# A change to a kernel

A Trainium2 kernel in raw Bass. Each change is traced through the code before it is run; then its result is given, and at the end why.

## The inputs

From the reference program:

~~~python
D_MODEL = 1024
BATCH = 1
SEQ = 256
DEPTH = 2
CHUNK = 64
POOL_WIDTH = D_MODEL // 4
POOL_WINDOWS = (2, 4, 8, 16)
POOL_GROUPS = len(POOL_WINDOWS)
POOL_GROUP_DIM = POOL_WIDTH // POOL_GROUPS
CONV_WIDTH = D_MODEL // 4
CONV_KERNEL = 31
ATTN_HEADS = 8
HEAD_DIM = 64
ATTN_WIDTH = ATTN_HEADS * HEAD_DIM
N_BRANCH = 3
Q_BLOCK = 128
D_FF = 2816
N_EXPERTS = 8
TOP_K = 2
D_FF_EXPERT = 3584
EPS = 1e-6
N_DENSE = (DEPTH + 1) // 2
N_MOE = DEPTH // 2
OFF_POOL = 0
OFF_CONV = OFF_POOL + POOL_WIDTH
OFF_Q = OFF_CONV + 2 * CONV_WIDTH
OFF_K = OFF_Q + ATTN_WIDTH
OFF_V = OFF_K + ATTN_WIDTH
OFF_F = OFF_V + ATTN_WIDTH
OFF_G = OFF_F + ATTN_HEADS
IN_COLS = OFF_G + N_BRANCH * D_MODEL
kernel_name = "hybrid_pool_conv_fox_moe_trunk"
_drawn_inputs = setup_inputs
def setup_inputs(seed: int = 0) -> dict:
    key = jax.random.key(seed)
    ks = jax.random.split(key, 32)
    L, D = DEPTH, D_MODEL
    nrm = lambda k, shape, fan_in: jax.random.normal(k, shape, jnp.float32) * (fan_in ** -0.5)
    gain = lambda k, shape: 1.0 + 0.05 * jax.random.normal(k, shape, jnp.float32)
    small = lambda k, shape: 0.02 * jax.random.normal(k, shape, jnp.float32)
    return {
        "x": jax.random.normal(ks[0], (BATCH, SEQ, D), jnp.float32),
        "g_mix": gain(ks[1], (L, D)),
        "w_in": nrm(ks[2], (L, D, IN_COLS), D),
        "b_gate": small(ks[3], (L, N_BRANCH * D)),
        "b_forget": jax.random.uniform(ks[4], (L, ATTN_HEADS), jnp.float32, 1.0, 6.0),
        "pool_w": nrm(ks[5], (L, POOL_GROUPS, POOL_GROUP_DIM, POOL_GROUP_DIM), POOL_GROUP_DIM),
        "pool_scale": gain(ks[6], (L, POOL_WIDTH)),
        "conv_w": nrm(ks[7], (L, CONV_KERNEL, CONV_WIDTH), CONV_KERNEL),
        "conv_b": small(ks[8], (L, CONV_WIDTH)),
        "conv_ln_g": gain(ks[9], (L, CONV_WIDTH)),
        "conv_ln_b": small(ks[10], (L, CONV_WIDTH)),
        "q_norm_g": gain(ks[11], (L, HEAD_DIM)),
        "k_norm_g": gain(ks[12], (L, HEAD_DIM)),
        "w_br_pool": nrm(ks[13], (L, POOL_WIDTH, D), POOL_WIDTH),
        "w_br_conv": nrm(ks[14], (L, CONV_WIDTH, D), CONV_WIDTH),
        "w_br_attn": nrm(ks[15], (L, ATTN_WIDTH, D), ATTN_WIDTH),
        "w_out": nrm(ks[16], (L, D, D), D),
        "g_ffn": gain(ks[17], (L, D)),
        "ffn_w1": nrm(ks[18], (N_DENSE, D, D_FF), D),
        "ffn_w3": nrm(ks[19], (N_DENSE, D, D_FF), D),
        "ffn_w2": nrm(ks[20], (N_DENSE, D_FF, D), D_FF),
        "router_w": nrm(ks[21], (N_MOE, D, N_EXPERTS), D),
        "exp_w1": nrm(ks[22], (N_MOE, N_EXPERTS, D, D_FF_EXPERT), D),
        "exp_w3": nrm(ks[23], (N_MOE, N_EXPERTS, D, D_FF_EXPERT), D),
        "exp_w2": nrm(ks[24], (N_MOE, N_EXPERTS, D_FF_EXPERT, D), D_FF_EXPERT),
    }
def setup_inputs(seed=0):
    import zlib
    import numpy as np
    out = dict(_drawn_inputs(seed))
    spreads = {}
    factors = {'b_gate': 2.678, 'conv_ln_b': 2.748, 'k_norm_g': 3.007}
    for name, (base, spread) in spreads.items():
        noise = np.random.default_rng([zlib.crc32(name.encode()), seed]).standard_normal(out[name].shape)
        drawn = base * np.exp(spread * noise) if base else spread * noise
        out[name] = __import__('jax').numpy.asarray(drawn.astype(out[name].dtype))
    for name, factor in factors.items():
        out[name] = (out[name] * factor).astype(out[name].dtype)
    return out
~~~

## The kernel

This version passes the check below. Parts that the changes do not touch are left out, as marked.

~~~python
from contextlib import ExitStack
import numpy as np
import concourse.bass as bass
from concourse import mybir
F32 = mybir.dt.float32
F32R = mybir.dt.float32r
I32 = mybir.dt.int32
U32 = mybir.dt.uint32
ALU = mybir.AluOpType
ACT = mybir.ActivationFunctionType
AX_X = mybir.AxisListType.X
P = 128
D = 1024
KC = D // P
S = 256
TT = S // P
DEPTH = 2
HEADS = 8
HD = 64
WINDOWS = (2, 4, 8, 16)
TAPS = 31
PAD = TAPS - 1
CONVC = 2
OFF_POOL, OFF_CONV, OFF_Q, OFF_K, OFF_V, OFF_F, OFF_G = 0, 256, 768, 1280, 1792, 2304, 2312
# ... lines 25 to 32 left out
C_IDENT, C_HALVES, C_UPTO, C_ONES, C_AFTER, C_BEFORE, C_MASK, C_IOTA, C_POOL = range(9)
N_CONST = C_POOL + 3 * len(WINDOWS)
A_GMIX, A_GFFN, A_BGATE, A_PSCALE, A_CONVW, A_CONVB, A_LNG, A_LNB, A_QG, A_KG, A_BF = (
    0, 8, 16, 40, 42, 104, 106, 108, 110, 111, 112)
# ... lines 37 to 43 stand in the diff
EXP_BLOCKS = D_EXP // 512
JOB_PIECES = 6 * EXP_BLOCKS
WIDE = 3
BASE = [0, MIX_PIECES + DENSE_PIECES]
# ... lines 48 to 57 stand in the diff
GATHER_BANKS = (0, 5, 1, 6)
COMBINE_BANKS = (5, 4, 6, 7)
# ... lines 60 to 74 stand in the diff
    out += [(attn[:, :, 512 * i:512 * i + 512], 4) for i in range(2)]
    out += [(wout[:, :, 256 * i:256 * i + 256], KC) for i in range(4)]
    assert len(out) == MIX_PIECES
    return out
def trunk(nc, xt, consts, params, w_in, w_br_pool, w_br_conv, w_br_attn, w_out,
          ffn_w1, ffn_w3, ffn_w2, exp_w1, exp_w3, exp_w2, out):
    with ExitStack() as ctx:
# ... lines 82 to 85 left out
        bank = [ctx.enter_context(nc.psum_tensor(f"bank{i}", [P, 512], F32)) for i in range(8)]
# ... lines 87 to 90 left out
        xT = sb("xT", [P, KC, S])
        hf = sb("h_full", [P, KC, S])
        wfH = sb("wf_high", [P, SMALL], F32R)
        wfL = sb("wf_low", [P, SMALL], F32R)
        hH = sb("h_high", [P, KC, S], F32R)
        hL = sb("h_low", [P, KC, S], F32R)
        cst = sb("cst", [P, N_CONST, P])
        par = sb("par", [P, DEPTH, N_PARAM])
        rt = sb("rt", [P, 512])
        rinv = sb("rinv", [P, 512])
        ones = sb("ones", [P, P])
        misc = sb("misc", [P, 8])
        warm, root2, rtok = misc[:, 0:1], misc[:, 2:4], misc[:, 4:6]
        f8 = rinv[0:8, S:2 * S]
# ... lines 105 to 128 left out
        qk = hf
        xgf = gate[:, 0:8, :]
        qsq = gate[:, 20:24, :].rearrange("p a b -> p (a b)").rearrange("p (u n) -> p u n", u=2)
        pt_ = gate[:, 18:20, :]
        pooled = gate[:, 16:18, :]
        with ExitStack() as dense_:
            def db(name, shape, dt=F32):
                return dense_.enter_context(nc.sbuf_tensor(name, shape, dt))
            zero = db("zero", [P, 512], F32R)
            sl = db("sl", [P, 512])
            gu = db("gu", [P, 512])
# ... lines 140 to 145 stand in the diff
        guE = hf[:, 4:8, :].rearrange("p a b -> p (a b)")
        sb("fill_ht", [P, 16])
# ... lines 148 to 169 left out
        jobs = sb("jobs", [P, 3, TT, 12])
        jobf = sb("jobf", [P, 16])
# ... lines 172 to 179 stand in the diff
            scores max_done exp_done prob_done prob_t prob_t_out pv values_copied two_merged merged merged_high merged_low
            dve_step act_step wf_high wf_low zeros par_in tables ones_set f_raw f_copied d_y
# ... lines 182 to 188 left out
        def C(i, n=1):
            return cst[:, i:i + n, :].rearrange("p a b -> p (a b)")
        def A(l, i, n=1):
            return par[:, l, i:i + n]
        ident = C(C_IDENT)
        def fold(ap, k):
            return ap.rearrange("p (k n) -> p k n", k=k)
        def num(c, r):
            return c if isinstance(r, int) and r == 0 else r * RING + c
        def unit_ready(eng, l, u):
            if UNIT_LAST[u]:
                eng.wait_ge(s["used"], BASE[l] + UNIT_PIECE[u] + 1)
            else:
                eng.wait_ge(s["unit_part"], PARTS * l + UNIT_LAST[:u + 1].count(False))
        def x_ready(eng, nn, m):
            if nn == 0:
                eng.wait_ge(x_in[m], 16)
            elif nn == 2:
                eng.wait_ge(s["d_res"], m + 1)
            else:
                eng.wait_ge(s["unit_used_dve"], len(DVE_UNITS) * (nn // 2) + DVE_UNITS.index(33 + m) + 1)
# ... lines 210 to 213 left out
        def split_high(act, c, r=0):
            act.wait_ge(raw_in[c % RING], 16 * (c // RING + 1) if isinstance(r, int) else r * 16 + 16 * (c // RING + 1))
            nc.scalar.activation(wh[c % RING][:], raw[c % RING][:], ACT.Copy).then_inc(s["high_done"], 1)
        def split_low(dve, c, r=0):
            dve.wait_ge(s["high_done"], num(c + 1, r))
            nc.vector.tensor_tensor(wl[c % RING][:], raw[c % RING][:], wh[c % RING][:].bitcast(F32),
                                    ALU.subtract).then_inc(s["split_done"], 1)
        def take_piece(pe, c, r=0, k=KC):
            pe.wait_ge(s["split_done"], num(c + 1, r))
            return fold(wh[c % RING][:], k), fold(wl[c % RING][:], k)
        def products(pe, dst, terms, start=True, stop=True):
            for i, (lh, ll, rh, rl) in enumerate(terms):
                pe.matmul(dst, lh, rh, start=start and i == 0, stop=False)
                pe.matmul(dst, lh, rl, start=False, stop=False)
                last = pe.matmul(dst, ll, rh, start=False, stop=stop and i == len(terms) - 1)
            return last
# ... lines 230 to 238 stand in the diff
            for l in range(DEPTH):
# ... lines 240 to 245 stand in the diff
                    load_piece(sp, DENSE0 + 1, 0, d3[:, :, 0:S], KC)
                    with sp.Fori(0, (DENSE_BLOCKS - 1) // 2) as i:
                        for u in range(2):
                            c = DENSE0 + 2 + 3 * u
                            at = bass.ds(i * (2 * S) + (u + 1) * S, S)
# ... lines 251 to 287 left out
        def _(pool):
            for l in range(DEPTH):
# ... lines 290 to 293 left out
                for m in range(4):
                    pool.wait_ge(s["unit_used_dve"], len(DVE_UNITS) * l + DVE_UNITS.index(25 + m) + 1)
                    dst = hf[:, 2 * m:2 * m + 2, :]
                    nc.gpsimd.tensor_tensor(dst, dst, gate[:, 8 + 2 * m:8 + 2 * m + 2, :],
                                            ALU.add).then_inc(s["two_merged"], 1)
            pool.wait_ge(s["unit_used_dve"], len(DVE_UNITS) + DVE_UNITS.index(33) + 1)
# ... lines 300 to 305 left out
        def _(act):
            def squares(nn, m):
                if m == 0:
                    nc.scalar.activation(warm, warm, ACT.Sqrt)
# ... lines 310 to 346 stand in the diff
                        g = 2 * (u - P_GATE) + m
                        ins = nc.scalar.activation(gate[:, g, :], bank[UNIT_BANK[u]][:, m * S:m * S + S], ACT.Tanh,
                                                   bias=half[:, g:g + 1], scale=0.5)
                    ins.then_inc(s["unit_used_act"], 1)
                def merged_high(m):
                    act.wait_ge(s["merged"], 4 * l + m + 1)
                    nc.scalar.activation(hH[:, 2 * m:2 * m + 2, :], hf[:, 2 * m:2 * m + 2, :], ACT.Copy,
                                         scale=0.5).then_inc(s["merged_high"], 1)
                for n in range(3, MIX_PIECES):
                    if 16 <= n <= 23:
# ... lines 357 to 360 left out
                        nc.scalar.activation(probT[:], bank[6][:, 0:384], ACT.Copy).then_inc(s["prob_t_out"], 1)
                    if 14 <= n <= 21:
                        h = n - 14
                        act.wait_ge(s["max_done"], 2 * (8 * l + h) + 2)
                        for t, (a, z) in enumerate(((0, 128), (128, 384))):
# ... lines 366 to 371 stand in the diff
                    if n == 13:
                        act.wait_ge(s["pooled_ready"], l + 1)
                        nc.scalar.activation(pooled, fold(bank[3][:], 2), ACT.Copy).then_inc(s["pool_in_ready"], 1)
                    if n == 15:
                        act.wait_ge(s["y_full"], 2 * l + 1)
                        nc.scalar.activation(yH[:, 0:2, :], yf[:], ACT.Copy).then_inc(s["y_high_done"], 1)
                    if n >= 18 and n <= 24 and n % 2 == 0:
# ... lines 379 to 385 stand in the diff
                        act.wait_ge(s["ln_var"], l + 1)
                        nc.scalar.activation(rt[:, 0:S], bank[3][:, S:2 * S], ACT.Sqrt, bias=A(0, A_EPS),
                                             scale=1.0 / 256).then_inc(s["ln_root"], 1)
                    if n == 23:
                        act.wait_ge(s["ln_v"], 2 * l + 2)
# ... lines 391 to 420 stand in the diff
                        gate_out(n - 3)
                    if n >= 17 and n <= 23 and n % 2 == 1:
# ... lines 423 to 426 left out
                        nc.scalar.activation(attn[c % 2], bank[7][:, 0:S], ACT.Copy).then_inc(s["values_copied"], 1)
# ... lines 428 to 430 left out
                if l == 0:
                    squares(1, 0)
                    squares(1, 1)
                    split_high(act, b + MIX_PIECES)
                    squares(1, 2)
                    split_high(act, b + MIX_PIECES + 1)
# ... lines 437 to 443 stand in the diff
                norm(1)
                def block_steps(par_, before, last=False):
                    act.wait_ge(s["used"], before * 3 + (DENSE0 + 2) - last)
                    nc.scalar.activation(sl[:], bank[par_][:], ACT.Silu).then_inc(s["d_silu"], 1)
                    act.wait_ge(s["d_mult"], before + 1)
                    nc.scalar.activation(gH2 if last else gH[:], gu[:], ACT.Copy).then_inc(s["d_high"], 1)
                with act.Fori(0, (DENSE_BLOCKS - 1) // 2) as i:
                    for u in range(2):
# ... lines 452 to 455 left out
                        split_high(act, c + 2, i)
                split_high(act, DENSE0 + DENSE_PIECES - 1)
                block_steps(0, DENSE_BLOCKS - 1, last=True)
# ... lines 459 to 465 stand in the diff
                    ins = nc.scalar.activation(root2[:, t:t + 1], bank[(3, 6)[t]][:, 0:1], ACT.Sqrt, bias=A(0, A_EPS),
                                               scale=1.0 / D)
                ins.then_inc(s["norm_root"], 1)
                act.wait_ge(s["norm_step"], 4)
                for f, (t, half_) in enumerate(GROUPS):
                    act.wait_ge(s["xg_turned"], f + 1)
                    nc.scalar.activation(htH[:, t, 512 * half_:512 * half_ + 512], bank[XG_BANKS[f]][:], ACT.Copy,
                                         scale=rtok[:, t:t + 1]).then_inc(s["ht_high"], 1)
                for f, (t, half_) in enumerate(GROUPS):
                    act.wait_ge(s["x_turned"], f + 1)
                    nc.scalar.activation(xacc[:, t, 512 * half_:512 * half_ + 512], bank[X_BANKS[f]][:],
                                         ACT.Copy).then_inc(s["x_copied"], 1)
                def gather_out(g, count):
                    act.wait_ge(s["m_gather"], count + g + 1)
                    dst = (hgH if g < 2 else hgL)[:, 4 * (g % 2):4 * (g % 2) + 4, :]
# ... lines 481 to 533 left out
                with act.Fori(1, njobs) as j:
# ... lines 535 to 546 stand in the diff
        def _(dve):
            steps = [0]
            def step(ins):
                ins.then_inc(s["dve_step"], 1)
# ... lines 551 to 556 stand in the diff
                dve.wait_ge(s["norm_step"], nn + 1)
                def low(g):
                    dve.wait_ge(s["h_high_done"], 4 * nn + g + 1)
# ... lines 560 to 600 stand in the diff
                    for c, k in taps[tapped[0]:tapped[0] + n]:
                        tapped[0] += 1
                        w = A(l, A_CONVW + c * TAPS + k)
# ... lines 604 to 607 left out
                        ins = nc.vector.scalar_tensor_tensor(out=cv[:, c, :], in0=zp[:, c, k:k + S], scalar=w,
# ... lines 609 to 625 left out
                def branch(u):
# ... lines 627 to 631 left out
                    ins = nc.vector.scalar_tensor_tensor(out=to, in0=g, scalar=1.0, in1=fold(bank[UNIT_BANK[u]][:], 2),
# ... lines 633 to 659 left out
                for n in range(3, MIX_PIECES):
# ... lines 661 to 671 left out
                    if n == 16:
                        dve.wait_ge(s["y_high_done"], 6 * l + 1)
                        nc.vector.tensor_tensor(yL[:, 0:2, :], yf[:], yH[:, 0:2, :].bitcast(F32),
# ... lines 675 to 681 stand in the diff
                                                           in1=cv[:, c, :], op0=ALU.mult, op1=ALU.add).then_inc(s["ln_zc"], 1)
                    if n == 22:
# ... lines 684 to 690 left out
                        for c in range(CONVC):
                            nc.vector.tensor_scalar(cv[:, c, :], cv[:, c, :], A(l, A_LNB + c), None,
                                                    ALU.add).then_inc(s["ln_v"], 1)
# ... lines 694 to 709 left out
                    if n == 26:
# ... lines 711 to 714 left out
                        branch(31)
# ... lines 716 to 739 stand in the diff
                            nc.vector.tensor_tensor(nlf[:, :, at:at + 8], fg[:, 3, :].rearrange("p (t h) -> p t h", t=TT),
                                                    fg[:, 4, :].rearrange("p (t h) -> p t h", t=TT),
# ... lines 742 to 748 stand in the diff
                    run_taps(TAPS_AT.get(n, 0))
                for m in range(4):
                    residual(33 + m)
                    if l == 0 and m in (1, 2):
                        split_low(dve, b + MIX_PIECES + m - 1)
# ... lines 754 to 760 stand in the diff
                nc.vector.memset(zero[:].bitcast(F32), 0.0).then_inc(s["zeros"], 1)
                def block_steps(par_, before, last=False):
# ... lines 763 to 765 left out
                    nc.vector.tensor_tensor(gu[:], sl[:], bank[2 + par_][:], ALU.mult).then_inc(s["d_mult"], 1)
                    dve.wait_ge(s["d_high"], before + 1)
                    nc.vector.tensor_tensor(gL2 if last else gL[:], gu[:], (gH2 if last else gH[:]).bitcast(F32),
                                            ALU.subtract).then_inc(s["d_low"], 1)
# ... lines 770 to 780 left out
                for m in range(4):
                    if m < 3:
                        dve.wait_ge(s["d_y"], m + 1)
                    else:
# ... lines 785 to 790 stand in the diff
                cols = slice(512 * half_, 512 * half_ + 512)
                dve.wait_ge(s["ht_high"], f + 1)
                nc.vector.scalar_tensor_tensor(out=htL[:, t, cols], in0=bank[XG_BANKS[f]][:], scalar=rtok[:, t:t + 1],
                                               in1=htH[:, t, cols].bitcast(F32), op0=ALU.mult,
                                               op1=ALU.subtract).then_inc(s["ht_low"], 1)
            def route():
# ... lines 797 to 799 left out
                dve.wait_ge(s["f_raw"], 3)
                nc.vector.tensor_copy(f8, bank[7][0:8, S:2 * S]).then_inc(s["f_copied"], 1)
                dve.wait_ge(s["norm_root"], 4)
# ... lines 803 to 883 left out
            def experts():
# ... lines 885 to 952 left out
                for q in range(4):
# ... lines 954 to 965 stand in the diff
        def _(pe):
            def norm_stats(nn, m):
                pe.wait_ge(s["squares"], 4 * nn + m + 1)
                for k in (2 * m, 2 * m + 1):
                    ins = pe.matmul(bank[3][:, 0:S], ones[:], hf[:, k, :], start=k == 0, stop=k == KC - 1)
                if m == 3:
                    ins.then_inc(s["norm_stats"], 1)
            def small_h(dst, at, nn):
                terms = []
                for k in range(KC):
                    if k % 2 == 0:
                        pe.wait_ge(s["h_low_done"], 4 * nn + k // 2 + 1)
                    terms = [(wfH[:, at + 8 * k:at + 8 * k + P], wfL[:, at + 8 * k:at + 8 * k + P], hH[:, k, :], hL[:, k, :])]
                    ins = products(pe, dst, terms, start=k == 0, stop=k == KC - 1)
                ins.then_inc(s["f_raw"], 1)
# ... lines 981 to 990 left out
            def channel_unit(l, u, H, L, act_h, act_l, columns, between=None):
                bank_free(l, u)
                K = H.shape[1]
                for m in range(2):
                    if m and between:
                        between()
                    c0 = columns + m * P
                    for k in range(K):
                        ins = products(pe, bank[UNIT_BANK[u]][:, m * S:m * S + S], [
                            (H[:, k, c0:c0 + P], L[:, k, c0:c0 + P], act_h[:, k, :], act_l[:, k, :])],
                            start=k == 0, stop=k == K - 1)
# ... lines 1002 to 1013 stand in the diff
                    pe.wait_ge(s["f_soft"], 2 * l + 2)
# ... lines 1015 to 1032 left out
                def bias_sums():
                    pe.wait_ge(s["nlf_in"], 2 * l + 2)
                    pe.wait_ge(s["qk_root"], 4 * l + 3)
                    pe.matmul(bank[6][0:64, 0:128], nlf[:, 0, :], C(C_UPTO), start=True, stop=True)
                    pe.matmul(bank[6][0:64, 128:384], nlf[:, 0, :], C(C_UPTO, 2), start=True, stop=False)
# ... lines 1038 to 1043 stand in the diff
                        pe.wait_ge(s["head_rows"], l + 1)
                        pe.wait_ge(s["rows_zero"], l + 1)
# ... lines 1046 to 1062 left out
                def head_values(h):
# ... lines 1064 to 1067 left out
                    v = slice(HD * h, HD * h + HD)
                    pe.matmul(bank[7][rows, 0:S], vt[:, 0, v], probT[:, 0:S], start=True, stop=False)
                    pe.matmul(bank[7][rows, P:S], vt[:, 1, v], probT[:, S:S + P], start=False,
# ... lines 1071 to 1102 stand in the diff
                        head_scores(n - 10)
                    if 12 <= n <= 19:
# ... lines 1105 to 1108 left out
                for n in range(P_BRPOOL, P_OUT):
# ... lines 1110 to 1112 left out
                    H, L = take_piece(pe, b + n, 0, K)
# ... lines 1114 to 1116 left out
                for n in range(P_OUT, MIX_PIECES):
# ... lines 1118 to 1120 left out
                    H, L = take_piece(pe, b + n)
# ... lines 1122 to 1141 left out
            def dense():
# ... lines 1143 to 1152 left out
                def down(c, r, count, stop=False):
                    gh, gl = (gH2, gL2) if stop else (gH, gL)
                    H, L = take_piece(pe, c, r, 2)
# ... lines 1156 to 1163 left out
                    ins.then_inc(s["used"], 1)
# ... lines 1165 to 1169 left out
                with pe.Fori(0, (DENSE_BLOCKS - 1) // 2) as i:
                    for u in range(2):
                        c = DENSE0 + 2 + 3 * u
                        up(c, i, 1 - u)
# ... lines 1174 to 1185 stand in the diff
                def token_sums(m):
                    pe.wait_ge(s["squares"], 12 + m + 1)
# ... lines 1188 to 1362 left out
        lo, at = HD * (g % 2), A_POOLW + P * (g // 2) + HD * (g % 2)
# ... lines 1364 to 1385 left out
~~~

## The check

Each version is built for the chip and then run in the instruction-level simulator with its race detector on. The run must end, and the outputs must be finite and agree with the reference within bounds. A version can fail by a data race, a semaphore race, a deadlock, NaN or inf, wrong values, a read of memory that it has not written, or a refusal by the build. The simulator fills memory that was never written with NaN and refuses most reads of bytes that still belong to an earlier tile.

## Change 1, to the kernel above

~~~diff
--- before.py
+++ after.py
@@ -37,7 +37,7 @@
 A_EPS, A_EPS64, A_POOLW, A_WF, A_ROUTER = 120, 121, 122, 378, 442
 N_PARAM = A_ROUTER + 56 + P
 SMALL = 2 * KC * 8 - 8 + P
-P_CONV, P_Q, P_K, P_V, P_POOL, P_GATE, P_BRPOOL, P_BRCONV, P_BRATTN, P_OUT = 0, 2, 4, 6, 8, 9, 21, 22, 23, 25
+P_V, P_CONV, P_Q, P_K, P_POOL, P_GATE, P_BRPOOL, P_BRCONV, P_BRATTN, P_OUT = 0, 2, 4, 6, 8, 9, 21, 22, 23, 25
 MIX_PIECES = 29
 DENSE_BLOCKS = D_FF // S
 DENSE_PIECES = 3 * DENSE_BLOCKS
@@ -48,10 +48,10 @@
 DENSE0 = MIX_PIECES
 MOE0 = BASE[1] + MIX_PIECES
 UNITS = 37
-ACT_UNITS = [1, 6, 7, 8] + list(range(9, 21))
-DVE_UNITS = [0, 2, 3, 4, 5] + list(range(21, 37))
+ACT_UNITS = [0, 1, 3, 8] + list(range(9, 21))
+DVE_UNITS = [2, 4, 5, 6, 7] + list(range(21, 37))
 UNIT_PIECE = list(range(21)) + [21] * 4 + [22] * 4 + [23] * 2 + [24] * 2 + list(range(25, 29))
-UNIT_BANK = [0, 1, 2, 4, 5, 0, 1, 2, 5] + [u % 3 for u in range(9, UNITS)]
+UNIT_BANK = [0, 1, 2, 4, 5, 0, 1, 2, 4] + [u % 3 for u in range(9, UNITS)]
 UNIT_BEFORE = [max((v for v in range(u) if UNIT_BANK[v] == UNIT_BANK[u]), default=None) for u in range(UNITS)]
 UNIT_LAST = [u + 1 == UNITS or UNIT_PIECE[u + 1] != UNIT_PIECE[u] for u in range(UNITS)]
 PARTS = UNIT_LAST.count(False)
@@ -60,15 +60,16 @@
 XG_BANKS, X_BANKS = (4, 5, 1, 2), (3, 6, 4, 3)
 GROUPS = ((0, 0), (1, 0), (0, 1), (1, 1))
 TURN_BANKS = (4, 7)
-TAPS_AT = {4: 6, 5: 6, 6: 1, 7: 1, 8: 1, 9: 1, 10: 8, 11: 8, 12: 6, 13: 5, 14: 5, 15: 4}
-TAPS_AHEAD = {12: 2, 13: 3, 14: 2, 15: 3}
+TAPS_AT = {6: 6, 7: 6, 8: 1, 9: 1, 10: 2, 11: 2, 12: 6, 13: 5, 14: 5, 15: 4, 16: 5, 17: 4}
+TAPS_AHEAD = {12: 2, 13: 3, 14: 2, 15: 3, 16: 3, 17: 2}
+XG_TURN = {0: 0, 2: 1, 3: 2}
 HIGH_ORDER = {0: 1, 4: 2, 5: 3, 6: 4, 2: 5, 7: 6}
 LOW_ORDER = {0: 1, 4: 2, 5: 3, 6: 4, 2: 5, 7: 6}
 def pieces_of_mixer(l, w_in, w_br_pool, w_br_conv, w_br_attn, w_out):
     win = w_in[l].rearrange("(k p) n -> p k n", p=P)
     wout = w_out[l].rearrange("(k p) n -> p k n", p=P)
     attn = w_br_attn[l].rearrange("(k p) n -> p k n", p=P)
-    columns = [OFF_CONV, OFF_CONV + 256, OFF_Q, OFF_Q + 256, OFF_K, OFF_K + 256, OFF_V, OFF_V + 256, OFF_POOL]
+    columns = [OFF_V, OFF_V + 256, OFF_CONV, OFF_CONV + 256, OFF_Q, OFF_Q + 256, OFF_K, OFF_K + 256, OFF_POOL]
     columns += [OFF_G + 256 * i for i in range(12)]
     out = [(win[:, :, c:c + 256], KC) for c in columns]
     out += [(w_br_pool[l].rearrange("(k p) n -> p k n", p=P), 2), (w_br_conv[l].rearrange("(k p) n -> p k n", p=P), 2)]
@@ -140,6 +141,7 @@
             db("fill_g", [P, 16])
             gH = db("g_high", [P, 512], F32R)
             gL = db("g_low", [P, 512], F32R)
+            db("fill_last", [P, 1664])
             gH2 = db("g_high_last", [P, 512], F32R)[:]
             gL2 = db("g_low_last", [P, 512], F32R)[:]
         slE = hf[:, 0:4, :].rearrange("p a b -> p (a b)")
@@ -172,8 +174,8 @@
         jobi = sb("jobi", [P, 16], I32)
         gcol = sb("gate_column", [P, TT])
         gslot = sb("gate_of_slot", [P, 1])
-        names = """const_in high_done split_done used
-            squares norm_stats norm_root norm_h h_high_done h_low_done norm_step xg_high xg_low xg_full
+        names = """const_in gains_in high_done split_done used
+            squares norm_stats norm_root norm_h h_high_done h_low_done norm_step norm_row norm_col xg_high xg_low xg_full
             f_logits f_soft nlf_zero rows_zero nlf_in consts_r head_rows bias_sum bias_high bias_low unit_part ln_taps unit_used_act unit_used_dve
             qk_sq qk_stats qk_root pool_in_ready pooled_ready pool_lin
             y_full y_high_done y_low_done ln_mean ln_zc ln_sq ln_var ln_root ln_v ln_th
@@ -230,9 +232,9 @@
         block = ctx.enter_context(nc.Block())
         @block.sync
         def _(sp):
+            sp.dma_start(par[:, 0, 0:A_POOLW], params[:, 0, 0:A_POOLW]).then_inc(s["gains_in"], 16)
             for m in range(4):
                 sp.dma_start(xT[:, 2 * m:2 * m + 2, :], xt[:, 2 * m:2 * m + 2, :]).then_inc(x_in[m], 16)
-            sp.dma_start(par[:], params).then_inc(s["par_in"], 16)
             d1 = ffn_w1[0].rearrange("(k p) n -> p k n", p=P)
             d3 = ffn_w3[0].rearrange("(k p) n -> p k n", p=P)
             d2 = ffn_w2[0].rearrange("(b k p) n -> b p k n", p=P, k=2)
@@ -240,6 +242,9 @@
                 for n, (src, k) in enumerate(pieces_of_mixer(l, w_in, w_br_pool, w_br_conv, w_br_attn, w_out)):
                     load_piece(sp, BASE[l] + n, 0, src, k)
                     if l == 0 and n == 1:
+                        sp.dma_start(par[:, 0, A_POOLW:], params[:, 0, A_POOLW:]).then_inc(s["par_in"], 16)
+                        sp.dma_start(par[:, 1, :], params[:, 1, :]).then_inc(s["par_in"], 16)
+                    if l == 0 and n == 2:
                         sp.dma_start(cst[:], consts).then_inc(s["const_in"], 16)
                 if l == 0:
                     load_piece(sp, DENSE0, 0, d1[:, :, 0:S], KC)
@@ -310,37 +315,40 @@
                 x_ready(act, nn, m)
                 nc.scalar.activation(hf[:, 2 * m:2 * m + 2, :], xT[:, 2 * m:2 * m + 2, :],
                                      ACT.Square).then_inc(s["squares"], 1)
-            def x_scaled(m):
-                x_ready(act, 3, m)
+            def x_scaled(nn, m):
+                x_ready(act, nn, m)
                 for k in (2 * m, 2 * m + 1):
-                    ins = nc.scalar.activation(yH[:, k, :], xT[:, k, :], ACT.Copy, scale=A(1, A_GFFN + k))
+                    ins = nc.scalar.activation(yH[:, k, :], xT[:, k, :], ACT.Copy,
+                                               scale=A(nn // 2, (A_GMIX, A_GFFN)[nn % 2] + k))
                 ins.then_inc(s["xg_high"], 1)
-                squares(3, m)
+                squares(nn, m)
+                if nn < 3:
+                    return
                 for k in (2 * m, 2 * m + 1):
                     ins = nc.scalar.activation(xgf[:, k, :], xT[:, k, :], ACT.Copy, scale=A(1, A_GFFN + k))
                 ins.then_inc(s["xg_full"], 1)
+            def small_params(l):
+                act.wait_ge(s["par_in"], 32)
+                nc.scalar.activation(half[:], A(l, A_BGATE, 24), ACT.Copy, scale=0.5).then_inc(s["wf_high"], 1)
+                nc.scalar.activation(wfH[:], A(l, A_WF, SMALL), ACT.Copy).then_inc(s["wf_high"], 1)
             def norm(nn, ahead=()):
                 act.wait_ge(s["norm_stats"], nn + 1)
                 nc.scalar.activation(rt[:, 0:S], bank[3][:, 0:S], ACT.Sqrt, bias=A(0, A_EPS),
                                      scale=1.0 / D).then_inc(s["norm_root"], 1)
-                for c in ahead[:1]:
+                for c in ahead:
                     split_high(act, c)
+                if nn == 0:
+                    small_params(0)
                 for g in range(4):
                     act.wait_ge(s["norm_h"], 8 * nn + 2 * g + 2)
                     nc.scalar.activation(hH[:, 2 * g:2 * g + 2, :], hf[:, 2 * g:2 * g + 2, :],
                                          ACT.Copy).then_inc(s["h_high_done"], 1)
-                for c in ahead[1:]:
-                    split_high(act, c)
             def mixer(l):
                 b = BASE[l]
                 norm(2 * l, [0, 1] if l == 0 else [])
                 split_high(act, b + 2)
                 if l == 0:
                     act.wait_ge(s["const_in"], 16)
-                act.wait_ge(s["f_soft"], 2 * l + 1)
-                nc.scalar.activation(fg[:, 2, :], fg[:, 1, :], ACT.Exp, scale=-1.0).then_inc(s["act_step"], 1)
-                act.wait_ge(s["act_step"], 2 * l + 1)
-                nc.scalar.activation(fg[:, 3, :], fg[:, 2, :], ACT.Ln, bias=C(C_ONES)[:, 0:1]).then_inc(s["act_step"], 1)
                 def gate_out(u):
                     unit_ready(act, l, u)
                     for m in range(2):
@@ -366,6 +374,11 @@
                             nc.scalar.activation(prob[:, h % 2, a:z], bank[4 + h % 2][:, a:z], ACT.Exp,
                                                  bias=negmax[:, h % 2, t:t + 1],
                                                  accum_out=psum_[:, h % 2, t:t + 1]).then_inc(s["exp_done"], 1)
+                    if n == 6:
+                        act.wait_ge(s["f_soft"], 2 * l + 1)
+                        nc.scalar.activation(fg[:, 2, :], fg[:, 1, :], ACT.Exp, scale=-1.0).then_inc(s["act_step"], 1)
+                        act.wait_ge(s["act_step"], 2 * l + 1)
+                        nc.scalar.activation(fg[:, 3, :], fg[:, 2, :], ACT.Ln, bias=C(C_ONES)[:, 0:1]).then_inc(s["act_step"], 1)
                     if n == 5:
                         nc.scalar.activation(identr[:], ident, ACT.Copy).then_inc(s["consts_r"], 1)
                         nc.scalar.activation(maskr[:], C(C_MASK), ACT.Copy).then_inc(s["consts_r"], 1)
@@ -379,7 +392,7 @@
                         c = (n - 18) // 2
                         act.wait_ge(s["values_copied"], 4 * l + c + 1)
                         nc.scalar.activation(yH[:, 4 + c, :], attn[c % 2], ACT.Copy).then_inc(s["y_high_done"], 1)
-                    if n == 20:
+                    if n == 21:
                         act.wait_ge(s["ln_zc"], 2 * l + 2)
                         nc.scalar.activation(cs[:], cv[:], ACT.Square).then_inc(s["ln_sq"], 1)
                     if n == 22:
@@ -391,30 +404,38 @@
                         nc.scalar.activation(cs[:], cv[:], ACT.Tanh, scale=0.5).then_inc(s["ln_th"], 1)
                         act.wait_ge(s["y_full"], 2 * l + 2)
                         nc.scalar.activation(yH[:, 2:4, :], yf[:], ACT.Copy).then_inc(s["y_high_done"], 1)
-                    if 5 <= n <= 8:
+                    if 7 <= n <= 10:
                         u = n - 3
                         unit_ready(act, l, u)
                         nc.scalar.activation(qsq[:, u % 2, :], bank[UNIT_BANK[u]][:], ACT.Square).then_inc(s["qk_sq"], 1)
                     split_high(act, b + n)
-                    if n == 4:
-                        unit_ready(act, l, 1)
-                        nc.scalar.activation(cs[:].rearrange("p c t -> p (c t)"), bank[1][:], ACT.Tanh,
+                    if n in (3, 4):
+                        u = n - 3
+                        unit_ready(act, l, u)
+                        act.wait_ge(s["norm_col"], l + 1)
+                        for t in range(TT):
+                            v0 = 256 * (u - P_V)
+                            ins = nc.scalar.activation(vt[:, t, v0:v0 + 256],
+                                                       bank[(UNIT_BANK[u], 5)[t and u == P_V]][:, t * 256:t * 256 + 256],
+                                                       ACT.Copy, scale=rtok[:, t:t + 1])
+                        ins.then_inc(s["unit_used_act"], 1)
+                    if n == 6:
+                        unit_ready(act, l, 3)
+                        nc.scalar.activation(cs[:].rearrange("p c t -> p (c t)"), bank[UNIT_BANK[3]][:], ACT.Tanh,
                                              scale=0.5).then_inc(s["unit_used_act"], 1)
-                    if 6 <= n <= 9:
+                    if 8 <= n <= 11:
                         u = n - 4
-                        act.wait_ge(s["qk_stats"], 4 * l + u - 1)
+                        act.wait_ge(s["qk_stats"], 4 * l + u - P_Q + 1)
                         if u > P_Q:
                             act.wait_ge(s["unit_used_dve"], len(DVE_UNITS) * l + DVE_UNITS.index(u - 1) + 1)
                         q = u < P_K
                         nc.scalar.activation(rt[:], bank[6 + u % 2][:], ACT.Sqrt,
                                              bias=A(0, A_EPS64 if q else A_EPS),
                                              scale=1.0 if q else 1.0 / HD).then_inc(s["qk_root"], 1)
-                    if 9 <= n <= 11:
-                        u = n - 3
-                        unit_ready(act, l, u)
-                        dst = pt_ if u == P_POOL else vt[:, :, 256 * (u - P_V):256 * (u - P_V) + 256]
-                        nc.scalar.activation(dst, fold(bank[UNIT_BANK[u]][:], 2), ACT.Copy).then_inc(s["unit_used_act"], 1)
                     if n == 11:
+                        unit_ready(act, l, P_POOL)
+                        nc.scalar.activation(pt_, fold(bank[UNIT_BANK[P_POOL]][:], 2), ACT.Copy).then_inc(s["unit_used_act"], 1)
+                    if n == 12:
                         act.wait_ge(s["bias_sum"], l + 1)
                         nc.scalar.activation(crow[0:64, :], bank[6][0:64, 0:384], ACT.Copy).then_inc(s["bias_high"], 1)
                     if 12 <= n <= 23:
@@ -437,7 +458,7 @@
                     squares(1, 3)
                 else:
                     for m in range(4):
-                        x_scaled(m)
+                        x_scaled(3, m)
                         if m < 3:
                             split_high(act, MOE0 + m)
             def dense():
@@ -459,7 +480,7 @@
                 split_high(act, BASE[1])
                 split_high(act, BASE[1] + 1)
                 for m in range(4):
-                    squares(2, m)
+                    x_scaled(2, m)
             def experts():
                 act.wait_ge(s["norm_stats"], 4)
                 for t in range(TT):
@@ -535,12 +556,12 @@
                     job(j)
                 y_out(njobs)
             act.wait_ge(s["ones_set"], 1)
+            act.wait_ge(s["gains_in"], 16)
             for m in range(4):
-                squares(0, m)
-            act.wait_ge(s["par_in"], 16)
+                x_scaled(0, m)
             for l in range(DEPTH):
-                nc.scalar.activation(half[:], A(l, A_BGATE, 24), ACT.Copy, scale=0.5).then_inc(s["wf_high"], 1)
-                nc.scalar.activation(wfH[:], A(l, A_WF, SMALL), ACT.Copy).then_inc(s["wf_high"], 1)
+                if l:
+                    small_params(l)
                 mixer(l)
                 dense() if l == 0 else experts()
         @block.vector
@@ -551,6 +572,9 @@
                 steps[0] += 1
             def stepped():
                 dve.wait_ge(s["dve_step"], steps[0])
+            def small_low(l):
+                dve.wait_ge(s["wf_high"], 2 * l + 2)
+                nc.vector.tensor_tensor(wfL[:], A(l, A_WF, SMALL), wfH[:].bitcast(F32), ALU.subtract).then_inc(s["wf_low"], 1)
             def norm(nn):
                 dve.wait_ge(s["norm_root"], nn + 1)
                 nc.vector.reciprocal(rinv[:, 0:S], rt[:, 0:S]).then_inc(s["norm_step"], 1)
@@ -560,41 +584,34 @@
                     nc.vector.tensor_tensor(hL[:, 2 * g:2 * g + 2, :], hf[:, 2 * g:2 * g + 2, :],
                                             hH[:, 2 * g:2 * g + 2, :].bitcast(F32),
                                             ALU.subtract).then_inc(s["h_low_done"], 1)
+                if nn == 0:
+                    split_low(dve, 0)
                 for k in range(KC):
+                    if nn == 0 and k == 4:
+                        split_low(dve, 1)
+                        small_low(0)
                     nc.vector.scalar_tensor_tensor(
                         out=hf[:, k, :], in0=xT[:, k, :], scalar=A(nn // 2, (A_GMIX, A_GFFN)[nn % 2] + k),
                         in1=rinv[:, 0:S], op0=ALU.mult, op1=ALU.mult).then_inc(s["norm_h"], 1)
                     if k >= 3 and k % 2:
                         low(k // 2 - 1)
                 low(3)
-            def x_scaled_low(m):
-                dve.wait_ge(s["xg_high"], m + 1)
+            def x_scaled_low(nn, m):
+                dve.wait_ge(s["xg_high"], 4 * XG_TURN[nn] + m + 1)
                 for k in (2 * m, 2 * m + 1):
                     ins = nc.vector.scalar_tensor_tensor(
-                        out=yL[:, k, :], in0=xT[:, k, :], scalar=A(1, A_GFFN + k), in1=yH[:, k, :].bitcast(F32),
-                        op0=ALU.mult, op1=ALU.subtract)
+                        out=yL[:, k, :], in0=xT[:, k, :], scalar=A(nn // 2, (A_GMIX, A_GFFN)[nn % 2] + k),
+                        in1=yH[:, k, :].bitcast(F32), op0=ALU.mult, op1=ALU.subtract)
                 ins.then_inc(s["xg_low"], 1)
             def mixer(l):
                 b = BASE[l]
                 norm(2 * l)
-                if l == 0:
-                    split_low(dve, 0)
-                    dve.wait_ge(s["f_raw"], l + 1)
-                    nc.vector.tensor_copy(f8, bank[3][0:8, S:2 * S]).then_inc(s["f_copied"], 1)
-                    split_low(dve, 1)
+                dve.wait_ge(s["norm_row"], l + 1)
+                nc.vector.tensor_copy(rtok, bank[7][:, 0:TT]).then_inc(s["norm_col"], 1)
                 split_low(dve, b + 2)
                 step(nc.vector.memset(zp[:, :, 0:PAD], 0.0))
-                if l:
-                    dve.wait_ge(s["f_raw"], l + 1)
-                    nc.vector.tensor_copy(f8, bank[3][0:8, S:2 * S]).then_inc(s["f_copied"], 1)
-                dve.wait_ge(s["f_logits"], l + 1)
-                step(nc.vector.tensor_tensor(
-                    fg[:, 0, :].rearrange("p (t h) -> p t h", t=TT), bank[3][:, 256:272].rearrange("p (t h) -> p t h", t=TT),
-                    A(l, A_BF, 8).unsqueeze(1).to_broadcast([P, TT, HEADS]), ALU.add))
-                stepped()
-                nc.vector.scalar_tensor_tensor(out=fg[:, 1, :], in0=fg[:, 0, :], scalar=-1.0, in1=fg[:, 0, :],
-                                               op0=ALU.mult, op1=ALU.max).then_inc(s["f_soft"], 1)
-                nc.vector.tensor_scalar(fg[:, 4, :], fg[:, 0, :], 0.0, None, ALU.min).then_inc(s["f_soft"], 1)
+                dve.wait_ge(s["f_raw"], l + 1)
+                nc.vector.tensor_copy(f8, bank[3][0:8, S:2 * S]).then_inc(s["f_copied"], 1)
                 taps = [(c, k) for k in range(TAPS) for c in range(CONVC)]
                 tapped = [0]
                 def run_taps(n):
@@ -675,7 +692,7 @@
                                                 ALU.subtract).then_inc(s["y_low_done"], 1)
                     if n in (19, 21, 23):
                         y_low_attn((n - 19) // 2)
-                    if n == 19:
+                    if n == 20:
                         dve.wait_ge(s["ln_mean"], l + 1)
                         for c in range(CONVC):
                             nc.vector.scalar_tensor_tensor(out=cv[:, c, :], in0=bank[3][:, 0:S], scalar=-1.0 / 256,
@@ -716,24 +733,33 @@
                         merged_low(2)
                         branch(32)
                         merged_low(3)
+                    if n == 5:
+                        dve.wait_ge(s["f_logits"], l + 1)
+                        step(nc.vector.tensor_tensor(
+                            fg[:, 0, :].rearrange("p (t h) -> p t h", t=TT), bank[3][:, 256:272].rearrange("p (t h) -> p t h", t=TT),
+                            A(l, A_BF, 8).unsqueeze(1).to_broadcast([P, TT, HEADS]), ALU.add))
+                        stepped()
+                        nc.vector.scalar_tensor_tensor(out=fg[:, 1, :], in0=fg[:, 0, :], scalar=-1.0, in1=fg[:, 0, :],
+                                                       op0=ALU.mult, op1=ALU.max).then_inc(s["f_soft"], 1)
+                        nc.vector.tensor_scalar(fg[:, 4, :], fg[:, 0, :], 0.0, None, ALU.min).then_inc(s["f_soft"], 1)
                     split_low(dve, b + n)
-                    if n == 4:
-                        dve.wait_ge(s["unit_used_act"], len(ACT_UNITS) * l + 1)
+                    if n == 6:
+                        dve.wait_ge(s["unit_used_act"], len(ACT_UNITS) * l + ACT_UNITS.index(3) + 1)
                         step(nc.vector.tensor_scalar(cs[:], cs[:], 0.5, 0.5, ALU.mult, ALU.add))
                         stepped()
-                        nc.vector.tensor_tensor(zp[:, :, PAD:], cs[:], fold(bank[0][:], 2),
+                        nc.vector.tensor_tensor(zp[:, :, PAD:], cs[:], fold(bank[UNIT_BANK[2]][:], 2),
                                                 ALU.mult).then_inc(s["unit_used_dve"], 1)
                         dve.wait_ge(s["unit_used_dve"], len(DVE_UNITS) * l + 1)
-                    if 6 <= n <= 9:
+                    if 8 <= n <= 11:
                         u = n - 4
-                        dve.wait_ge(s["qk_root"], 4 * l + u - 1)
+                        dve.wait_ge(s["qk_root"], 4 * l + u - P_Q + 1)
                         step(nc.vector.reciprocal(rinv[:], rt[:]))
                         stepped()
                         nc.vector.scalar_tensor_tensor(
-                            out=qk[:, 2 * (u - 2):2 * (u - 2) + 2, :], in0=fold(bank[UNIT_BANK[u]][:], 2),
+                            out=qk[:, 2 * (u - P_Q):2 * (u - P_Q) + 2, :], in0=fold(bank[UNIT_BANK[u]][:], 2),
                             scalar=A(l, A_QG if u < P_K else A_KG), in1=fold(rinv[:], 2),
                             op0=ALU.mult, op1=ALU.mult).then_inc(s["unit_used_dve"], 1)
-                    if n == 7:
+                    if n == 9:
                         dve.wait_ge(s["act_step"], 2 * l + 2)
                         dve.wait_ge(s["nlf_zero"], l + 1)
                         for at in (0, 32):
@@ -742,7 +768,7 @@
                                                     ALU.subtract).then_inc(s["nlf_in"], 1)
                         nc.vector.tensor_tensor(sel8[:], ident[:, 0:8], ident[:, 32:40],
                                                 ALU.add).then_inc(s["head_rows"], 1)
-                    if n == 11:
+                    if n == 12:
                         dve.wait_ge(s["bias_high"], l + 1)
                         nc.vector.tensor_tensor(crow[32:64, :], bank[6][32:64, 0:384], crow[32:64, :].bitcast(F32),
                                                 ALU.subtract).then_inc(s["bias_low"], 1)
@@ -754,7 +780,7 @@
                     elif l:
                         if m < 3:
                             split_low(dve, MOE0 + m)
-                        x_scaled_low(m)
+                        x_scaled_low(3, m)
                 dve.wait_ge(s["unit_used_dve"], len(DVE_UNITS) * (l + 1))
             def dense():
                 norm(1)
@@ -785,6 +811,9 @@
                         dve.wait_ge(s["used"], BASE[1])
                     nc.vector.tensor_tensor(xT[:, 2 * m:2 * m + 2, :], xT[:, 2 * m:2 * m + 2, :], fold(bank[4 + m][:], 2),
                                             ALU.add).then_inc(s["d_res"], 1)
+                    if m:
+                        x_scaled_low(2, m - 1)
+                x_scaled_low(2, 3)
                 dve.wait_ge(s["d_res"], 4)
             def ht_low(f):
                 t, half_ = GROUPS[f]
@@ -954,12 +983,13 @@
                     add_rows(njobs * 4, q)
             nc.vector.memset(warm, 1.0).then_inc(s["ones_set"], 1)
             nc.vector.memset(ones[:], 1.0).then_inc(s["ones_set"], 1)
-            dve.wait_ge(s["par_in"], 16)
+            dve.wait_ge(s["gains_in"], 16)
             for m in range(4):
                 dve.wait_ge(x_in[m], 16)
+                x_scaled_low(0, m)
             for l in range(DEPTH):
-                dve.wait_ge(s["wf_high"], 2 * l + 2)
-                nc.vector.tensor_tensor(wfL[:], A(l, A_WF, SMALL), wfH[:].bitcast(F32), ALU.subtract).then_inc(s["wf_low"], 1)
+                if l:
+                    small_low(l)
                 mixer(l)
                 dense() if l == 0 else experts()
         @block.tensor
@@ -1002,12 +1032,35 @@
                 ins.then_inc(s["used" if UNIT_LAST[u] else "unit_part"], 1)
             def mixer(l):
                 b = BASE[l]
-                pe.wait_ge(s["wf_low"], l + 1)
-                small_h(bank[3][:, S:2 * S], 0, 2 * l)
+                def values_first(H, L):
+                    dst = bank[0][:, 0:256], bank[5][:, 256:512]
+                    def part(t, ks):
+                        for k in ks:
+                            if k % 2 == 0:
+                                pe.wait_ge(s["xg_low"], 4 * XG_TURN[2 * l] + k // 2 + 1)
+                            at = slice(t * P, t * P + P)
+                            ins = products(pe, dst[t], [(yH[:, k, at], yL[:, k, at], H[:, k, :], L[:, k, :])],
+                                           start=k == 0, stop=k == KC - 1)
+                        return ins
+                    for t in range(TT):
+                        part(t, range(6))
+                    if l:
+                        for m in range(4):
+                            norm_stats(2, m)
+                    for t in range(TT):
+                        ins = part(t, range(6, KC))
+                    ins.then_inc(s["used"], 1)
+                def norm_column():
+                    if l == 0:
+                        pe.wait_ge(s["const_in"], 16)
+                    pe.wait_ge(s["norm_step"], 2 * l + 1)
+                    for t in range(TT):
+                        ins = pe.matmul(bank[7][:, t:t + 1], rinv[:, t * P:t * P + P], ident[:, 0:1], start=True, stop=True)
+                    ins.then_inc(s["norm_row"], 1)
                 def q_k_stats(u):
                     if l == 0 and u == P_Q:
                         pe.wait_ge(s["const_in"], 16)
-                    pe.wait_ge(s["qk_sq"], 4 * l + u - 1)
+                    pe.wait_ge(s["qk_sq"], 4 * l + u - P_Q + 1)
                     pe.matmul(bank[6 + u % 2][:], C(C_HALVES), qsq[:, u % 2, :], start=True, stop=True).then_inc(s["qk_stats"], 1)
                 def pool_means():
                     pe.wait_ge(s["unit_used_act"], len(ACT_UNITS) * l + 4)
@@ -1038,6 +1091,8 @@
                     pe.matmul(bank[6][0:64, 256:384], nlf[:, 1, :], C(C_UPTO), start=False,
                               stop=True).then_inc(s["bias_sum"], 1)
                 def head_scores(h):
+                    if h % 4 == 0:
+                        pe.wait_ge(s["unit_used_dve"], len(DVE_UNITS) * l + DVE_UNITS.index(P_K + h // 4) + 1)
                     if h == 0:
                         pe.wait_ge(s["bias_low"], l + 1)
                         pe.wait_ge(s["consts_r"], 2 * l + 2)
@@ -1071,32 +1126,40 @@
                               stop=True).then_inc(s["pv"], 1)
                 for n in range(P_BRPOOL):
                     H, L = take_piece(pe, b + n)
-                    if n in (P_V, P_V + 1, P_POOL):
+                    if n == P_V:
+                        values_first(H, L)
+                    elif n in (P_V + 1, P_POOL):
                         bank_free(l, n)
+                        a_h, a_l = (hH, hL) if n == P_POOL else (yH, yL)
                         for t in range(TT):
-                            if t and n == P_V:
+                            if t and n == P_POOL:
                                 q_k_stats(n - 1)
+                            elif t:
+                                norm_column()
                             ins = products(pe, bank[UNIT_BANK[n]][:, t * 256:t * 256 + 256], [
-                                (hH[:, k, t * P:t * P + P], hL[:, k, t * P:t * P + P], H[:, k, :], L[:, k, :])
+                                (a_h[:, k, t * P:t * P + P], a_l[:, k, t * P:t * P + P], H[:, k, :], L[:, k, :])
                                 for k in range(KC)])
                         ins.then_inc(s["used"], 1)
                     else:
-                        channel_unit(l, n, H, L, hH, hL, 0, (lambda: q_k_stats(n - 1)) if 3 <= n <= 5 else None)
-                    if n == 0:
-                        if l == 0:
-                            pe.wait_ge(s["const_in"], 16)
+                        if n == P_Q:
+                            pe.wait_ge(s["unit_used_act"], len(ACT_UNITS) * l + 1)
+                        channel_unit(l, n, H, L, hH, hL, 0, (lambda: q_k_stats(n - 1)) if 5 <= n <= 7 else None)
+                    if n == P_V + 1:
+                        pe.wait_ge(s["wf_low"], l + 1)
+                        small_h(bank[3][:, S:2 * S], 0, 2 * l)
+                    if n == 2:
                         small_turn(3, S, l + 1, "f_logits")
-                    if n == 8:
+                    if n == 9:
                         bias_sums()
                     if n == 9:
                         pool_means()
                     if n == 10:
                         pool_map()
-                    if n == 15:
+                    if n == 16:
                         pe.wait_ge(s["y_full"], 2 * l + 1)
                         pe.wait_ge(s["ln_taps"], 2 * l + 2)
                         ln_sum(cv, 0, "ln_mean")
-                    if n == 18:
+                    if n == 19:
                         pe.wait_ge(s["ln_sq"], l + 1)
                         ln_sum(cs, S, "ln_var")
                     if 10 <= n <= 17:
@@ -1174,12 +1237,10 @@
                         up(c + 1, i, 3 - u)
                         down(c + 2, i, i * 2 + (u + 1))
                 down(DENSE0 + DENSE_PIECES - 1, 0, DENSE_BLOCKS, stop=True)
-                for m in range(4):
-                    norm_stats(2, m)
             def experts():
                 def logits(k):
                     if k % 2 == 0:
-                        pe.wait_ge(s["xg_low"], k // 2 + 1)
+                        pe.wait_ge(s["xg_low"], 4 * XG_TURN[3] + k // 2 + 1)
                     at = 64 + 8 * k
                     return products(pe, bank[7][:, S:2 * S], [
                         (wfH[:, at:at + P], wfL[:, at:at + P], yH[:, k, :], yL[:, k, :])], start=k == 0, stop=k == KC - 1)
~~~

### Trace

1. Inventory of the diff, in its order.
- Piece order: V becomes units 0 and 1, conv 2 and 3, Q 4 and 5, K 6 and 7, pool 8.
- Tables: `ACT_UNITS`, `DVE_UNITS`, pool bank 5 to 4, `TAPS_AT`, `TAPS_AHEAD`, `XG_TURN`, source columns.
- `fill_last` adds 6656 bytes before `gH2` and `gL2`. New semaphores are `gains_in`, `norm_row`, `norm_col`.
- SP: params split into one `gains_in` DMA and two `par_in` DMAs; constants load after piece 2.
- ACT: `x_scaled(nn, m)` for nn 0, 2, 3; `small_params`; exp/ln at n=6; V evacuation at 3 and 4 with scale `rtok`; Q/K steps two later; pool copy at 11; `bias_high` at 12; `ln_sq` at 21.
- DVE: `small_low`, splits inside norm, `x_scaled_low(nn, m)`, `rtok` copy, forget logits at 5, gate product at 6, Q/K at 8 to 11, nlf at 9, `bias_low` at 12, zero-mean at 20.
- PE: `values_first` on banks 0 and 5, `norm_column` on bank 7, `small_h` after unit 1, shifted sums, `norm_stats(2)` moved into `values_first`.

2. Are all parameters present before they are read? `gains_in` covers layer 0 columns below `A_POOLW` = 122, which include `A_EPS` 120, `A_GMIX` and `A_BF`. `small_params` waits `par_in` 32, the full total of two DMAs, so no partial count can pass. DVE reads `A_WF` after `wf_high`, behind that wait. Layer 1 gains are first read in `x_scaled(2, m)`, after it too.

3. Does the start of layer 0 lock? ACT `norm(0)` issues highs 0 and 1, then `small_params`, then waits `norm_h`. DVE does reciprocal, `split_low(0)`, four `norm_h` steps, `split_low(1)`, then `small_low` on `wf_high` 2. ACT reaches that increment provided `norm_h` is not needed first, and it is not. SP issues the par DMAs right after piece 1. PE needs split 1, then split 2, `norm_step` 1, `const_in`, then `wf_low` 1 and `h_low_done`; each is supplied without PE going further. DVE then waits `norm_row`, which PE issues before `small_h`. `split_low(2)` precedes the `f_raw` wait. No cycle.

4. Is the V arithmetic right? Matmul gives (x·g)·W per token. `norm_column` computes out[m] = sum over p of `rinv[p, tP+m] * ident[p, 0]`, that is `rinv[0, tP+m]`; the all-ones stats make all rows equal. `rtok` is `misc[:, 4:6]`, two columns, matching `bank[7][:, 0:TT]`. ACT scales by `rtok` after `norm_col`. The product equals the normalised V.

5. Banks of V. Unit 0 writes bank 0 columns 0:256 and bank 5 columns 256:512. The reader's index `t and u == P_V` gives bank 0 at t=0, bank 5 at t=1; for u=1 it is False, hence bank 1. The interleaved groups are in different banks, so a `start` in one cannot clear the other's written bits, and `norm_stats(2)` uses bank 3. Unit 4 takes bank 5 with no predecessor in `UNIT_BEFORE`; the explicit `if n == P_Q` wait on `unit_used_act` +1 closes it. That wait also puts the bank 7 read into `rtok` before `q_k_stats(5)`.

6. Layer 1 entry: does `values_first` collide with dense readers? Part t=0 reaches k=4 only with `xg_low` 4+3 = 7. `x_scaled_low(2, 2)` follows the residual add of m=3 in DVE order, and its ACT operand waited for `d_res` 3. Bank 5, read by the m=1 residual, is therefore free before t=1. Bank 0's last Silu precedes `d_high`, `d_low`, the last down and `d_res`. Bank 7's residual precedes `d_res` 4, squares 12, `norm_stats` 3 and `norm_step` 3, where `2*l+1` = 3.

7. `xg` counts: turns 0, 1, 2 produce 1 to 4, 5 to 8, 9 to 12. DVE, `values_first` and `logits` use 4 times the turn. `xg_full` is raised only for nn=3, so its count stays. Squares count 16 as before.

8. yH and yL reuse inside a mixer: ACT writes `yH[:, 0:2]` at 15, after `unit_ready(1)` at n=4, so the V reads are over. DVE rewrites yL after `y_high_done`, which inherits that.

9. Could `x_scaled(2, 0)` overwrite the dense tail's `gH2` while PE still reads it for later m? `fill_last` evidently moves those buffers, but the declarations of yH and yL are among the omitted lines; the overlap cannot be formed from the print. The same holds for space.

10. Q/K trips. u=4: square at ACT 7, stats inside PE 5, root at ACT 8 waiting `qk_stats` 1, DVE 8 waiting `qk_root` 1. u=7: square at ACT 10, stats inside PE 8, root at ACT 11 waiting 4. `qk` indices are 2*(u-4), 0 to 6, within hf. qsq for u=6 is rewritten after unit 6 is ready, later than stats 4.

11. Pool: bank 4 is freed from unit 3 by ACT at 6. PE 9 waits `unit_used_act` +4, raised at ACT 11, and the ACT list [0, 1, 3, 8] makes the fourth the pool. `head_scores(0)` on bank 4 comes after that wait.

12. Bias chain: `bias_sums` at PE 9 waits `qk_root` 3 (ACT 10, u=6, bank 6) and nlf (DVE 9, `act_step` from ACT 6). ACT 12 copies and DVE 12 subtracts after its split; PE `head_scores(0)` at n=10 waits `bias_low`. Does DVE wait for score 0 before its n=12 split? That would lock. The row-maximum code is in omitted lines (661 to 671 or 694 to 709). The printed ACT side needs `max_done` only at n=14, which a maximum at 13 would satisfy. This remains the main doubt and cannot be settled from the print.

13. Forget path: f8 copy, `small_turn` at PE 2, DVE logits at 5, `f_soft` before ACT 6. PE 2 needs only split 2 and, for `small_turn`, `f_copied`. No cycle.

14. Taps: `TAPS_AT` sums 6+6+1+1+2+2+6+5+5+4+5+4 = 47, ahead 15, total 62 = 31 × 2. They start at n=6, after zp is written and its wait. The last run at DVE 17; PE 16 waits `ln_taps` and DVE 17's split does not need unit 16 in the printed lines. Then DVE 20 centres, ACT 21 squares, PE 19 sums, ACT 22 roots. Each wait looks back to an earlier producer.

15. Weighing: counts, banks, values and the printed wait chains agree. The riskiest new access is the half of V in bank 5, closed by the `unit_used_act` wait at `P_Q` and, in layer 1, by the `xg_low` waits. Residual risks are the unseen row-maximum position (a deadlock) and the unseen placement of yH against `gH2`. The forecast is a pass.

Verdict before the run: it passes the check (chance of passing: 66 in 100).

### Result

The version passed the check. It also gave the right result on a Trainium2 chip.

## Why change 1 passed

A near version failed with a data race:

~~~text
PsumBankConflict: PSUM bank conflict (core 0): PE WRITE(bank3) and the earlier DVE READ(bank3) both use PSUM bank 3, partitions 0-31, and nothing orders them: the earlier instruction is DVE instruction #27 and engine PE is only synchronized with DVE instructions through #19.
Prior Instruction I-1704 : DVE TensorCopy wait:S[norm_row]>=1 out=[dt.float32@misc_set+4:[[8, 128], [1, 2]]] in=[dt.float32@bank3_set:[[512, 128], [1, 2]]]  update:S[norm_col]++1
[cut]
~~~

From that version to this one:

~~~diff
--- before.py
+++ after.py
@@ -608,5 +608,5 @@
                 norm(2 * l)
                 dve.wait_ge(s["norm_row"], l + 1)
-                nc.vector.tensor_copy(rtok, bank[3][:, 0:TT]).then_inc(s["norm_col"], 1)
+                nc.vector.tensor_copy(rtok, bank[7][:, 0:TT]).then_inc(s["norm_col"], 1)
                 split_low(dve, b + 2)
                 step(nc.vector.memset(zp[:, :, 0:PAD], 0.0))
@@ -1056,5 +1056,5 @@
                     pe.wait_ge(s["norm_step"], 2 * l + 1)
                     for t in range(TT):
-                        ins = pe.matmul(bank[3][:, t:t + 1], rinv[:, t * P:t * P + P], ident[:, 0:1], start=True, stop=True)
+                        ins = pe.matmul(bank[7][:, t:t + 1], rinv[:, t * P:t * P + P], ident[:, 0:1], start=True, stop=True)
                     ins.then_inc(s["norm_row"], 1)
                 def q_k_stats(u):
@@ -1241,5 +1241,5 @@
                 def logits(k):
                     if k % 2 == 0:
-                        pe.wait_ge(s["xg_low"], k // 2 + 1)
+                        pe.wait_ge(s["xg_low"], 4 * XG_TURN[3] + k // 2 + 1)
                     at = 64 + 8 * k
                     return products(pe, bank[7][:, S:2 * S], [
~~~

The place that could most easily have broken is the tiny read `nc.vector.tensor_copy(rtok, bank[7][:, 0:TT])`. `norm_row` orders it after PE's column matmuls, but the next PE write to the same bank also has to be ordered after the read.

The near version used bank 3. The next PE write there is the first matmul of `small_h(bank[3][:, S:2 * S], ...)`. It has waited only for `wf_low` and the first `h_low_done`. Counting DVE instructions, `small_low(0)` is #19 and the copy is #27, exactly the pair in the message. Disjoint columns do not help: the PSUM skill page states collisions by bank and quadrant, and the message names bank 3, partitions 0-31.

In bank 7 the next PE write is `q_k_stats(5)`, inside piece 6. At `n == P_Q`, PE has already passed `pe.wait_ge(s["unit_used_act"], len(ACT_UNITS) * l + 1)`. ACT raises that only after `act.wait_ge(s["norm_col"], l + 1)`, so the copy is complete.

The third differing hunk, `4 * XG_TURN[3]`, concerns a different ordering. Without the offset, the counts 1 to 4 are already met by turn 0, so the router would not wait for its own `yL`. The message does not show this fault.

The trace in hindsight. The forecast was right. Step 5 decided it: it put the bank 7 read before `q_k_stats(5)` through the `P_Q` wait on `unit_used_act`, the edge that bank 3 lacked. Step 7 recounted the `xg_low` turns, 1 to 4, 5 to 8 and 9 to 12, which covers the other differing line. Step 9 left `gH2` against `yH` open because the declarations are left out, and step 12 left the row-maximum position open for the same reason; the pass settles both for the simulator, and the chip run gave the right result. Step 15 ranked bank 5 as the riskiest access, while the near run failed on the `rtok` column.

To carry over. When a small result is parked in unused columns of a PSUM bank, find the next write to that bank by another engine and check that its waits cover the completion of the read, not only earlier instructions of the reading engine.
